# A change to a kernel

A Trainium2 kernel in raw Bass. Each change is traced through the code before it is run; then its result is given, and at the end why.

## The inputs

From the reference program:

~~~python
D_MODEL = 1024
BATCH = 1
SEQ = 512
DEPTH = 1
N_META = 16
ATT_HEADS = 4
ATT_HEAD_DIM = 64
ATT_V_DIM = 2 * ATT_HEAD_DIM
REC_HEADS = 4
REC_DK = 128
REC_DV = 128
ATT_WIDTH = ATT_HEADS * ATT_V_DIM
REC_WIDTH = REC_HEADS * REC_DV
MIX_WIDTH = ATT_WIDTH + REC_WIDTH
COL_SIZES = (
    ATT_HEADS * 2 * ATT_HEAD_DIM,
    ATT_HEADS * 2 * ATT_HEAD_DIM,
    ATT_WIDTH,
    REC_HEADS * REC_DK,
    REC_HEADS * REC_DK,
    REC_WIDTH,
    REC_WIDTH,
)
IN_COLS = sum(COL_SIZES)
SPLIT_POINTS = tuple(int(v) for v in np.cumsum(COL_SIZES)[:-1])
Q_BLOCK = 128
REC_CHUNK = 64
ROPE_THETA = 10000.0
PEER_HEADS = 8
PEER_QUERY_DIM = 256
N_KEYS = 128
N_EXPERTS = N_KEYS * N_KEYS
PEER_TOPK = 16
PEER_BLOCK = 128
EPS = 1e-6
DEPTH_2 = 4
N_MIXERS = 3
EXPAND = 2
D_INNER = EXPAND * D_MODEL
POOL_WINDOWS = (2, 4, 8, 16)
N_POOL_GROUPS = len(POOL_WINDOWS)
POOL_GROUP = D_INNER // N_POOL_GROUPS
CONV_WIDTH = 3
N_HEADS = 16
QK_NOPE_DIM = 128
QK_ROPE_DIM = 64
Q_LORA_RANK = 384
def setup_inputs(seed=0):
    out = dict(first_inputs(seed))
    for name, value in second_inputs(seed + 1).items():
        if name != "x":
            out[name + "_2"] = value
    return out
def setup_inputs(seed=0):
    import zlib
    import numpy as np
    out = dict(_drawn_inputs(seed))
    spreads = {}
    factors = {'diff_lambda_k2': 4.173,
     'pool_norm_2': 2.777,
     'pool_scale_2': 3.941,
     'conv_norm_2': 2.79,
     'mla_norm_2': 8.0,
     'mla_q_norm_2': 8.0,
     'mla_kv_norm_2': 8.0,
     'final_norm_2': 2.795}
    for name, (base, spread) in spreads.items():
        noise = np.random.default_rng([zlib.crc32(name.encode()), seed]).standard_normal(out[name].shape)
        drawn = base * np.exp(spread * noise) if base else spread * noise
        out[name] = __import__('jax').numpy.asarray(drawn.astype(out[name].dtype))
    for name, factor in factors.items():
        out[name] = (out[name] * factor).astype(out[name].dtype)
    return out
~~~

## The kernel

This version passes the check below. Parts that the changes do not touch are left out, as marked.

~~~python
import math
from contextlib import ExitStack
import numpy as np
import concourse.bass as bass
from concourse import mybir
F32 = mybir.dt.float32
F32R = mybir.dt.float32r
BF16 = mybir.dt.bfloat16
PARTS = 3
BATCH = 8
PAIRED = 8
I32 = mybir.dt.int32
U32 = mybir.dt.uint32
ALU = mybir.AluOpType
ACT = mybir.ActivationFunctionType
AX_X = mybir.AxisListType.X
P = 128
D = 1024
KD = D // P
T = 512
TT = T // P
M = 16
TM = T + M
TH = T // 2
EPS = 1e-6
BIG_NEG = -1e30
HEADS = 4
LAM_INIT = 0.8 - 0.6 * math.exp(-0.3 * 0)
GLA_LEVELS = 7
PEER_HEADS = 8
TOPK = 16
WHOLE, PART = 3, 4
CANDS = WHOLE * TOPK + (TOPK - WHOLE) * PART
KEYS = 128
SLOTS = PEER_HEADS * TOPK
DI = 2048
KI = DI // P
WINDOWS = (2, 4, 8, 16)
MLA_HEADS = 16
QL, KL = 3, 2
MLA_SCALE = (128 + 64) ** -0.5
COLUMNS = 53200
# ... lines 43 to 51 stand in the diff
KEPT = 8
SLAB = 8 * P
_FIRST = (("aq", 4), ("ak", 4), ("rf", 4), ("av", 4), ("rq", 4), ("ri", 4), ("rg", 4), ("wo", 8), ("wq", 16), ("sk", 2))
_SECOND = (("pin0", 32), ("pgrp0", 8), ("pout0", 16), ("cin", 64), ("cout", 16),
           ("mlat", 6), ("mz", 16), ("mqr", 3), ("mhead", 14), ("mout", 16),
           ("pin1", 32), ("pgrp1", 8), ("pout1", 16))
def _starts(parts, at):
    out = {}
    for name, n in parts:
        out[name] = at
        at += n
    return out, at
SLAB_AT, N_FIRST = _starts(_FIRST, 0)
U_AT = N_FIRST
_second_at, _end = _starts(_SECOND, N_FIRST + KEYS)
SLAB_AT.update(_second_at)
N_SECOND = _end - N_FIRST - KEYS
BY_VECTOR = ("aq", "rg", "pin0", "pgrp0", "pout0", "cin", "cout", "pin1", "pgrp1", "pout1")
def _low_counts():
    n, counts, vector = [0, 0], {}, set()
    for name, start, size in [(x, SLAB_AT[x], k) for x, k in _FIRST] + [("u", U_AT, KEYS)] + [(x, SLAB_AT[x], k) for x, k in _SECOND]:
        if name == "sk":
            continue
        who = name in BY_VECTOR
        for slab in range(start, start + size):
            by_vector = (who and not (name in ("pin0", "cin", "pin1") and slab < start + 7) or
                         name == "ri" and slab == start + 3 or
                         name == "u" and slab >= start + AHEAD * TT)
            n[by_vector] += 1
            counts[slab] = n[by_vector]
            if by_vector:
                vector.add(slab)
    return counts, vector
LOW_N, VECTOR_SLABS = _low_counts()
TILE_AT, N_TILES = _starts(
    (("aq", 4), ("ak", 4), ("rf", 4), ("av", 5), ("rq", 4), ("ri", 5), ("rg", 4), ("wo", 8), ("wq", 16), ("sk", 16),
     ("hid", KEYS), ("pin0", 32), ("pgrp0", 16), ("pout0", 8), ("cin", 64), ("cout", 8),
     ("mlat", 6), ("mz", 16), ("mqr", 8), ("mhead", 48), ("mout", 8),
     ("pin1", 32), ("pgrp1", 16), ("pout1", 8)), 0)
PAIRS = MLA_HEADS // 2
STEPS = PAIRS * TT
def _head_tiles():
    tiles = [("q", 0), ("k", 0), ("q", 1), ("k", 1)] + [("v", t) for t in range(TT)]
    at_step = {}
    for p in range(PAIRS):
        for n in range(TT):
            new = []
            if n < 2 and p + 1 < PAIRS:
                new = [("q", 2 * p + 2 + n), ("k", 2 * p + 2 + n)]
            elif n >= 2 and p // 2 + 1 < MLA_HEADS // 4:
                new = [("v", (p // 2 + 1) * TT + 2 * (p % 2) + n - 2)]
            at_step[TT * p + n] = list(range(len(tiles), len(tiles) + len(new)))
            tiles += new
    return tiles, at_step
HEAD_TILES, HEAD_TILES_AT = _head_tiles()
HEAD_TILE_N = {tile: j for j, tile in enumerate(HEAD_TILES)}
def _weight_places(tile):
    x, i = tile
    if x == "v":
        return [("v", i // TT, k) for k in range(KL)]
    first = (QL + KL) * i + (QL if x == "k" else 0)
    return [("w", w // 8, w % 8) for w in range(first, first + (QL if x == "q" else KL))]
def _head_slabs():
    order, last = [], {}
    for j, tile in enumerate(HEAD_TILES):
        for kind, i, _ in _weight_places(tile):
            if (kind, i) not in order:
                order.append((kind, i))
            last[order.index((kind, i))] = j
    return order, last
HEAD_SLABS, HEAD_SLAB_LAST = _head_slabs()
def _high_at_step():
    step_of = {j: step for step, tiles in HEAD_TILES_AT.items() for j in tiles}
    out, step = {}, 0
    for x in range(RING, len(HEAD_SLABS) + RING):
        step = max(step + 1 if x > RING else 0, step_of.get(HEAD_SLAB_LAST[x - RING], -1) + 1)
        out[step] = x
    return out
HIGH_AT_STEP = _high_at_step()
def _out_order():
# ... lines 132 to 222 left out
    def wait(self, n=None):
# ... lines 224 to 230 left out
def build(nc, a):
    with ExitStack() as ctx:
# ... lines 233 to 360 left out
        sc = [region(f"scores{tt}", 16, P) for tt in range(TT)]
# ... lines 362 to 471 left out
        whr = sem("slab_hi_ready")
        split = sem("slab_split")
        split_v_ = sem("slab_split_by_vector")
# ... lines 475 to 606 left out
        def _(sp):
# ... lines 608 to 613 left out
            def layer(name, n, first=True):
# ... lines 615 to 631 left out
                if turns > 1:
                    with sp.Fori(0, turns) as i:
# ... lines 634 to 671 left out
            with sp.Fori(0, AHEAD * TT // 4) as i:
# ... lines 673 to 686 left out
            for t in range(TD // STAGE):
                for r in range(PER_STAGE):
                    next_u(AHEAD * TT + PER_STAGE * t + r)
# ... lines 690 to 693 left out
                if t == 0:
                    sp.wait_ge(p_tc, 1 + GT)
# ... lines 696 to 748 left out
        def _(pool):
# ... lines 750 to 755 left out
            def split_slabs(s0, n):
                with pool.Fori(0, n // RING) as i:
# ... lines 758 to 789 left out
            split_slabs(U_AT + 16, AHEAD * TT - 16)
# ... lines 791 to 802 left out
        def _(pe):
# ... lines 804 to 912 left out
            def project8(name, n, x=(xh, xlo), between=None, fresh=None, done_tiles=0):
# ... lines 914 to 928 left out
                if done_tiles:
                    for r in range(done_tiles - 4, 4):
                        tiles(r, 1, None, 4)
                    with pe.Fori(0, (n - 8) // 4) as i:
# ... lines 933 to 940 left out
                if n - first >= 4 and (fresh or n > 4):
                    with pe.Fori(0, (n - first) // 4) as i:
# ... lines 943 to 957 left out
            def project16(name, x, ready, base=0):
                s0, t0 = SLAB_AT[name], TILE_AT[name]
                with pe.Fori(0, 2) as i:
# ... lines 961 to 1012 left out
            def scores(n):
                h, i = divmod(n, TT)
# ... lines 1015 to 1047 left out
            def weigh(n):
                h, i = divmod(n, TT)
# ... lines 1050 to 1111 left out
            pe.wait_ge(g_k, HEADS + 1)
            for n in range(TT):
                for h in range(HEADS):
                    if n == 0:
                        left, right = kdT[0:M, h, TT, :], ri[0:M, TT, h * P:(h + 1) * P]
                    else:
                        left, right = kdT[:, h, n - 1, :], ri[:, n - 1, h * P:(h + 1) * P]
                    mm = pe.matmul(psB[:, n, h * P:(h + 1) * P], left, right, start=True, stop=True)
                mm.then_inc(g_u, 1)
            pe.wait_ge(g_s, 1)
            sum_heads(0, 0)
            pe.wait_ge(out_, TILE_AT["rg"] + 4)
            pe.wait_ge(a_oc, HEADS)
            pe.wait_ge(g_s, TT)
            pe.wait_ge(g_q, 1)
            for h in range(HEADS):
                for c in range(TT):
                    o = psA[:, h, c * P:(c + 1) * P]
                    pe.matmul(o, ri[:, c, h * P:(h + 1) * P], pairT[:, h, c * P:(c + 1) * P], start=True, stop=False)
                    mm = pe.matmul(o, state[:, c, h, :], qd[:, h, c * P:(c + 1) * P], start=False, stop=True)
                mm.then_inc(g_o, 1)
            s0, t0 = SLAB_AT["wo"], TILE_AT["wo"]
            def attention_half(k):
                pe.wait_ge(m_h, k + 1)
                for r in range(4):
                    product(pe, psA[:, (t0 + r) % RING, :], pick(slab(s0 + r), k), pick((xh, mixed_lo), k), k == 0, False)
            pe.wait_ge(h_f, 1)
            for h in range(HEADS - 1):
                spread_factor(h, h + 1)
            pe.wait_ge(h_ms, 1)
            sum_heads(HEADS, 0)
            pe.wait_ge(m_h, 1)
            spread_factor(HEADS - 1, 1)
            for r in range(4):
                slab_in(pe, s0 + r)
            pe.wait_ge(n_m, HEADS)
            attention_half(0)
            attention_half(1)
            pe.wait_ge(h_f, 2)
            pe.wait_ge(h_ms, 2)
            for h in range(HEADS):
                pe.wait_ge(m_h, (2, 3, 3, 4)[h])
                spread_factor(h, (h + 2) % TT)
            attention_half(2)
            attention_half(3)
            for r in range(4):
                for k in range(HEADS, 8):
                    pe.wait_ge(m_h, k + 1)
                    mm = product(pe, psA[:, (t0 + r) % RING, :], pick(slab(s0 + r), k), pick((xh, mixed_lo), k), False, k == 7)
                mm.then_inc(done, 1)
            for r in range(4, 8):
                slab_in(pe, s0 + r)
                bank = free_bank(t0 + r)
                for k in range(8):
                    mm = product(pe, bank, pick(slab(s0 + r), k), pick((xh, mixed_lo), k), k == 0, k == 7)
                mm.then_inc(done, 1)
            first_tiles("ffn")
            project8("wq", 16, fresh=(xnr, NORM_AT["ffn"]), done_tiles=6)
            for s in (SLAB_AT["sk"], SLAB_AT["sk"] + 1):
                pe.wait_ge(loaded[s % RING], 16 * (s // RING + 1))
            pe.wait_ge(out_, TILE_AT["wq"] + 16)
            t0 = TILE_AT["sk"]
            for q in range(TT):
                tt = (q + GT) % TT
                for b in range(4):
                    bank = free_bank(t0 + 4 * q + b)
                    for c in range(4):
                        hp = 4 * b + c
                        w = slot[(SLAB_AT["sk"] + hp // 8) % RING][:, hp % 8, :]
                        mm = pe.matmul(bank[:, c * P:(c + 1) * P], qp[:, hp, tt * P:(tt + 1) * P], w, start=True, stop=True)
                    mm.then_inc(done, 1)
            for k in range(KD):
                o = psB[:, 2 + k // 4, k % 4 * P:(k % 4 + 1) * P]
                pe.matmul(o, xh[:, k, TD:T].bitcast(F32), ident, start=True, stop=False)
                mm = pe.matmul(o, xlo[:, k, TD:T].bitcast(F32), ident, start=False, stop=True)
            mm.then_inc(p_tp, 1)
            def ahead_tile(u, i=None, per=4):
                t = TILE_AT["hid"] + u
                slab_in(pe, U_AT + u, i, per)
                bank = free_bank(t, i, per)
# ... lines 1192 to 1206 stand in the diff
                b = psB[:, tt % 2, :]
# ... lines 1208 to 1213 stand in the diff
                    pe.wait_ge(p_oh, n + 1)
                    if n >= 4:
                        pe.wait_ge(p_st, n - 3)
                    for u in range(4):
                        for part in range(PARTS):
                            mm = pe.matmul(psB[:, q, u * P:(u + 1) * P], oneI[:, q // 2, part, 2 * (q % 2) + u // 2, :, u % 2],
                                           oneJ[:, 2 * q + u // 2, :, u % 2], start=part == 0, stop=part == PARTS - 1)
                    mm.then_inc(p_om, 1)
                    for u in range(n * PER_STAGE // 16, (n + 1) * PER_STAGE // 16):
                        ahead_tile(AHEAD * TT + u)
            ahead_tile(AHEAD * TT - 1)
            pe.wait_ge(p_tc, 1 + GT)
            for t in range(0, TD // STAGE, 2):
                spots(STAGE // 4 * t)
            for u in range(KEYS - TAIL, KEYS):
                ahead_tile(u)
            def out_bank(d):
                return psA[:, d, :] if d < 4 else psB[:, d - 4, :]
            def spread(g, gi=None, first=False):
                b, c = g % 2, g % 3
                for r in range(4):
                    pe.wait_ge(p_w, at(4 * g + r + 1, gi, 24))
                    pe.wait_ge(p_vs, at(4 * g + r + 1, gi, 24))
                    for d in range(KD):
                        mm = product(pe, out_bank(d)[:, 0:TD], pick((vhi[b], vlo[b]), r, slice(d * P, (d + 1) * P)),
                                     (ghi[c][:, :, r, :], glo[c][:, r, :]), first and r == 0, False)
                    mm.then_inc(p_y, 1)
            def spread_last(g):
                b, c = g % 2, g % 3
                pe.wait_ge(p_w, 4 * g + 4)
                pe.wait_ge(p_vs, 4 * g + 4)
                for d in range(KD):
                    for r in range(4):
                        product(pe, out_bank(d)[:, 0:TD], pick((vhi[b], vlo[b]), r, slice(d * P, (d + 1) * P)),
                                (ghi[c][:, :, r, :], glo[c][:, r, :]), False, r == 3)
                    if d == 0:
                        pe.wait_ge(r_use, 2 * SLOTS + 1)
                    pe.transpose(out_bank(d)[:, TD:T], y_sum[0][:, d * P:(d + 1) * P], ident).then_inc(p_yd, 1)
            pe.wait_ge(p_st, TD // 4)
            pe.wait_ge(out_, TILE_AT["hid"] + KEYS)
            spread(0, first=True)
            with pe.Fori(0, 5) as i:
                for g in range(1, 7):
                    spread(g, i)
            spread_last(GROUPS - 1)
            def pool_layer(j):
                first_tiles(f"pool{j}")
                project8(f"pin{j}", 32, fresh=(xnr, NORM_AT[f"pool{j}"]), done_tiles=4)
                pe.wait_ge(u_p, 16 * (j + 1))
                name = f"pgrp{j}"
                s0, t0 = SLAB_AT[name], TILE_AT[name]
                with pe.Fori(0, 2) as i:
                    for r in range(4):
                        slab_in(pe, s0 + r, i)
                        for half in range(2):
                            t = 2 * r + half
                            bank = free_bank(t0 + t, i, 8)
                            for k in range(4):
                                x = tuple(v[:, bass.ds(i * 8 + (t // 4 * 4 + k), 1), :].rearrange("p o n -> p (o n)")
                                          for v in (pooledh, pooled))
                                mm = product(pe, bank, pick(slab(s0 + r), 4 * half + k), x, k == 0, k == 3)
                            mm.then_inc(done, 1)
                if j == 0:
                    project16("pout0", (xx, zb_lo), z_h)
            pool_layer(0)
            first_tiles("conv")
            project8("cin", 64, fresh=(xnr, NORM_AT["conv"]), done_tiles=4)
            project16("cout", (yh, yb), c_y)
            first_tiles("mla")
            def norm_keys(r):
                if r == 0:
                    norm("kvlat")
            project8("mz", 16, between=norm_keys, fresh=(xnr, NORM_AT["mla"]))
            pe.wait_ge(out_, TILE_AT["mlat"] + 6)
            pe.wait_ge(xnr, NORM_AT["kvlat"] + KL)
            pe.matmul(psB[:, 2, :], rot, lat[:, QL + KL, :], start=True, stop=True).then_inc(s_perm, 1)
            s0, t0 = SLAB_AT["mqr"], TILE_AT["mqr"]
            def rotate_queries(t):
                pe.wait_ge(out_, t0 + t + 1)
                pe.wait_ge(s_rope, 2 * HEADS + max(t, 1))
# ... lines 1294 to 1319 left out
            def mla_scores(s):
                p, n = divmod(s, TT)
# ... lines 1322 to 1346 left out
            def mla_weigh(s):
                p, n = divmod(s, TT)
# ... lines 1349 to 1387 left out
            for s in range(STEPS):
                p, n = divmod(s, TT)
# ... lines 1390 to 1452 left out
        def _(act):
# ... lines 1454 to 1647 left out
            for n in range(HEADS * TT):
                h, i = divmod(n, TT)
# ... lines 1650 to 1677 left out
                    elif (name, r) == ("ri", TT):
                        for x in range(RING):
                            slab_high(SLAB_AT["rg"] + x)
                    elif name == "rg":
                        slab_high(SLAB_AT["wo"] + r)
                if n == 3:
                    act.wait_ge(out_, TILE_AT["rq"] + 4)
                    act.activation(q_rec, q_rec, ACT.Silu).then_inc(g_qs, 1)
                if n == FIRST_LEVEL + GLA_LEVELS + 2:
                    take_keys(0)
                    take_keys(1)
                    act.activation(el[:, :, 0:TT], cum[:, :, P - 1:T:P], ACT.Exp).then_inc(g_x, 1)
                    act.wait_ge(g_c, 2 * GLA_LEVELS)
                    act.activation(qd, cum[:, :, 0:T], ACT.Exp).then_inc(g_x, 1)
                    act.wait_ge(g_c, G_COPIES)
                    act.wait_ge(a_oc, HEADS - 1)
                    for x in range(HEADS - 1):
                        act.activation(head_sq[x], mixed[:, x, :], ACT.Square).then_inc(h_sq, 1)
                if n == HEADS * TT - 1:
                    act.activation(head_sq[h], psA[:, 3, :], ACT.Square).then_inc(h_sq, 1)
            take_filler("rg", TT - 1)
            act.wait_ge(out_, TILE_AT["rg"] + 4)
            act.activation(gate, gate, ACT.Silu).then_inc(g_gs, 1)
            head_root_of(1)
            slab_high(SLAB_AT["wo"] + 3)
            act.wait_ge(h_su, 1)
            for h in range(HEADS):
                act.wait_ge(g_o, h + 1)
                act.activation(head_sq[h], psA[:, h, :], ACT.Square).then_inc(h_sq, 1)
            head_root_of(2)
            wo, wq = SLAB_AT["wo"], SLAB_AT["wq"]
            norm("ffn", ready=(out_, TILE_AT["wo"]),
                 during=[(wo + 4 + k,) for k in range(6)] + [(), ()], behind=(wq + 2, wq + 3),
                 takes=lambda r: take_scaled("ffn", qp[:, r, :], r))
            for r in (6, 7):
                take(qp[:, r, :], TILE_AT["wq"] + r)
                slab_high(wq + 4 + r)
            with act.Fori(0, 1) as i:
                for r in range(4):
                    take(qp[:, bass.ds(i * 4 + (8 + r), 1), :].rearrange("p o n -> p (o n)"), TILE_AT["wq"] + 8 + r, i, 4)
                    slab_high(wq + 12 + r, i)
            for r in range(12, 16):
                take(qp[:, r, :], TILE_AT["wq"] + r)
                if r >= 14:
                    slab_high(wq + 4 + r)
            def take_scores(q):
                for b in range(4):
                    take(sc[q][:, 4 * b:4 * b + 4, :].rearrange("p a b -> p (a b)"), TILE_AT["sk"] + 4 * q + b)
            def gate_exp(tt):
                act.wait_ge(p_ge, tt + 1)
                act.activation(gates, gates, ACT.Exp).then_inc(p_gx, 1)
            def take_slots(tt):
                act.wait_ge(p_tp, tt + 2)
                for x, dst in enumerate((it_, jt_, gt_)):
                    mm = act.activation(dst[:, tt * P:(tt + 1) * P], psB[:, tt % 2, x * P:(x + 1) * P], ACT.Copy)
                mm.then_inc(p_tc, 1)
            def ahead_high(u, i=None, per=4):
                if u < KEYS - RING:
                    slab_high(U_AT + RING + u, i, per)
            def ahead_gelu(u, i=None, per=4, high=True):
                t = TILE_AT["hid"] + u
                if u >= KEYS - KEPT:
                    act.wait_ge(done, t + 1)
                    kept = u - KEYS + KEPT
                    act.activation(ge[kept // 4][:, kept % 4, :], psA[:, t % RING, 0:TD], ACT.Gelu).then_inc(out_, 1)
                    ahead_high(u)
                    return
                if u >= 4:
                    act.wait_ge(p_hw[u % 4], at(16 * (u // 4), i, 4 * per))
                act.wait_ge(done, at(t + 1, i, per))
                act.activation(early[u % 4], psA[:, t % RING, 0:TD], ACT.Gelu).then_inc(out_, 1)
                if high:
                    ahead_high(u, i, per)
                act.wait_ge(out_, at(t + 1, i, per))
                dst = a["early"][u] if i is None else a["early"][bass.ds(i * 4 + u, 1)].rearrange("o p t -> (o p) t")
                act.dma_start(dst, early[u % 4]).then_inc(p_hw[u % 4], 16)
            for q in range(TT):
                take_scores(q)
            for u in (2, 3):
                slab_high(U_AT + u)
# ... lines 1758 to 1776 stand in the diff
            ahead_high(AHEAD * TT - 2)
            ahead_gelu(AHEAD * TT - 1)
            for t in range(TD // STAGE):
                if t >= 2:
                    act.wait_ge(p_gw[t % 2], 16 * PIECES * (t // 2))
                for c in range(STAGE // 4):
                    act.wait_ge(p_om, STAGE // 4 * t + c + 1)
                    act.activation(stage[t % 2].rearrange("p g r t -> p (g r) t")[:, :, 4 * c:4 * c + 4]
                                   .rearrange("p j t -> p t j"),
                                   psB[:, c % 4, :].rearrange("p (t j) -> p t j", j=P), ACT.Copy).then_inc(p_st, 1)
                    for x in range(c * PER_STAGE // 16, (c + 1) * PER_STAGE // 16):
                        ahead_gelu(AHEAD * TT + PER_STAGE * t + x)
            def v_high(g):
                b = g % 2
                for r in range(4):
                    act.wait_ge(p_v[r], 16 * (g + 1))
                    act.activation(vhi[b][:, r, :], vbuf[b][:, r, :], ACT.Copy).then_inc(p_vh, 1)
            def weight_high(g):
                b = g % 3
                for r in range(4):
                    act.wait_ge(p_gm, 4 * g + r + 1)
                    act.activation(ghi[b][:, :, r, :], ge[b][:, r, :].rearrange("p (t n) -> p t n", n=STAGE),
                                   ACT.Copy).then_inc(p_gh, 1)
            act.wait_ge(p_om, TD // 4)
            act.wait_ge(p_gw[0], TD // STAGE // 2 * PIECES * 16)
            for u in range(KEYS - TAIL, KEYS):
                if u == KEYS - 1:
                    weight_high(0)
                ahead_gelu(u)
                if u == KEYS - TAIL:
                    v_high(0)
            act.wait_ge(p_gw[1], TD // STAGE // 2 * PIECES * 16)
            for g in range(1, GROUPS):
                v_high(g)
                weight_high(g)
                if g == len(U_ROWS_AT):
                    act.wait_ge(r_use, SLOTS)
                    act.activation(row_w, row_hid, ACT.Gelu).then_inc(p_gx, 1)
            for r in range(RING):
                slab_high(SLAB_AT["pin0"] + r)
            def pairs(s0):
                return [(s0 + 2 * k + 4, s0 + 2 * k + 5) for k in range(7)] + [()]
            mout = SLAB_AT["mout"]
            rest_of_out = [(mout + 7, mout + 8), (mout + 9,), ()] + [(mout + x, mout + x + 1) for x in (10, 12, 14, 16)] + [()]
            def pool_layer(j):
                s0 = SLAB_AT[f"pin{j}"]
                t0 = TILE_AT[f"pin{j}"]
                def first(r):
                    if r % 2:
                        take_scaled(f"pool{j}", zb[:, r // 2, :], r, func=ACT.Silu)
                    else:
                        take_scaled(f"pool{j}", upad[:, r // 2, M:TM], r)
                norm(f"pool{j}", ready=(out_, TILE_AT["mout"]) if j else (p_ya, 0),
                     during=rest_of_out if j else (), behind=(s0 + 2, s0 + 3) if j else (), takes=first)
                def turn(m0, i):
                    for c in range(2):
                        if m0 or i is not None:
                            act.wait_ge(u_p, at(16 * j + m0 + c - 1, i, 2))
                        take(upad[:, c, M:TM], t0 + 2 * (m0 + c), i, 4)
                        slab_high(s0 + 2 * (m0 + c) + 4, i)
                        m = m0 + c if i is None else None
                        z = zb[:, m, :] if i is None else zb[:, bass.ds(i * 2 + m0 + c, 1), :].rearrange("p o n -> p (o n)")
                        take(z, t0 + 2 * (m0 + c) + 1, i, 4, func=ACT.Silu)
                        slab_high(s0 + 2 * (m0 + c) + 5, i)
                with act.Fori(0, 7) as i:
                    turn(2, i)
                for r in range(RING, 8 + RING):
                    slab_high(SLAB_AT[f"pgrp{j}"] + r)
            pool_layer(0)
            cin, mz0, lat0 = SLAB_AT["cin"], SLAB_AT["mz"], SLAB_AT["mlat"]
            norm("conv", ready=(out_, TILE_AT["pout0"]), during=pairs(cin - 16), behind=(cin + 2, cin + 3),
                 takes=lambda x: take_scaled("conv", cbuf[:, x, :], x, func=ACT.Silu if x == 3 else ACT.Copy))
            def conv_turn(m, i):
                if m:
                    act.wait_ge(c_y, at(m, i, 1))
                for x in range(4):
                    take(cbuf[:, x, :], TILE_AT["cin"] + 4 * m + x, i, 4, func=ACT.Silu if x == 3 else ACT.Copy)
                    slab_high(cin + 4 * m + x + 4, i)
            with act.Fori(0, 15) as i:
                conv_turn(1, i)
# ... lines 1857 to 1877 left out
            with act.Fori(0, 2) as i:
# ... lines 1879 to 1964 left out
        def _(dve):
# ... lines 1966 to 2360 left out
            def gate_parts(tt):
                c = slice(tt * P, tt * P + P)
                dve.wait_ge(p_tc, tt + 2)
                step(dve.tensor_copy(places16[:, 0, c], it_[:, c]))
                step(dve.tensor_copy(places16[:, 1, c], jt_[:, c]))
                def part(x):
                    return parts16[:, tt * P // BATCH:(tt + 1) * P // BATCH, x, :]
# ... lines 2368 to 2389 left out
            for q in range(TT):
# ... lines 2391 to 2448 left out
                if q == 0:
                    step(dve.tensor_tensor(row_gate.rearrange("p (h k) -> p h k", k=TOPK), gates, of_head, ALU.mult))
                    number_rows()
                    continue
# ... lines 2453 to 2470 left out
            def onehots():
                every = iota2.unsqueeze(1).to_broadcast([P, BATCH // 2, P, 2])
                for x in range(ROW_STEPS):
# ... lines 2474 to 2486 left out
                    for u in range(x * PER_STAGE * BATCH // STAGE, (x + 1) * PER_STAGE * BATCH // STAGE):
                        slab_low(U_AT + AHEAD * TT + u)
# ... lines 2489 to 2491 left out
                    if x == 1:
                        gate_parts(GT - 1)
# ... lines 2494 to 2548 left out
            def pool_layer(j):
# ... lines 2550 to 2585 left out
                for g in range(1, len(WINDOWS)):
                    with dve.Fori(0, 2) as i:
# ... lines 2588 to 2595 left out
                with dve.Fori(0, 2) as i:
# ... lines 2597 to 2655 left out
            with dve.Fori(0, 15) as i:
# ... lines 2657 to 2728 left out
            for s in range(STEPS):
                p, n = divmod(s, TT)
# ... lines 2731 to 2889 left out
~~~

## The check

Each version is built for the chip and then run in the instruction-level simulator with its race detector on. The run must end, and the outputs must be finite and agree with the reference within bounds. A version can fail by a data race, a semaphore race, a deadlock, NaN or inf, wrong values, a read of memory that it has not written, or a refusal by the build. The simulator fills memory that was never written with NaN and refuses most reads of bytes that still belong to an earlier tile. The race detector takes semaphore waits and drains, with what follows from them, as order. Queue order serves between TensorE's matmuls and transposes, except in the row-tile case below; on another engine it does not order a compute instruction's write after an earlier compute instruction's read, whatever the distance. It also counts as data races, when nothing orders them, two engines on one PSUM bank and 32-partition quadrant, reads included; two matmuls from different row tiles of one tiling mode into one bank and quadrant; and two Pool instructions in which different Q7 cores both read or both write the same 16 partitions, the cores being counted from each operand's start partition. A wait on an engine's compute instruction covers its earlier compute instructions. Most reads of SBUF or PSUM bytes last written under another tensor's name are refused, padding included.

## Change 1, to the kernel above

~~~diff
--- before.py
+++ after.py
@@ -43,9 +43,9 @@
 STAGE = 64
 GT = TT - 1
 TD = GT * P
-AHEAD = 12
+AHEAD = 13
 TURNS = (AHEAD - 1) // 4
-PER_STAGE = 12
+PER_STAGE = 11
 PIECES = 8
 TAIL = KEYS - AHEAD * TT - PER_STAGE * (TD // STAGE)
 RING = 4
@@ -1192,15 +1192,7 @@
                 for k in range(8):
                     mm = product(pe, bank[:, 0:TD], pick(slab(U_AT + u), k), pick((xh, xlo), k, slice(0, TD)), k == 0, k == 7)
                 mm.then_inc(done, 1)
-            for q in range(TT):
-                with pe.Fori(0, TURNS) as i:
-                    for r in range(4):
-                        ahead_tile(AHEAD * q + r, i)
-                for r in range(4 * TURNS, AHEAD - (q == TT - 1)):
-                    ahead_tile(AHEAD * q + r)
-                if q == 0:
-                    continue
-                tt = q - 1
+            def turn_slots(tt):
                 pe.wait_ge(p_x, tt + 1)
                 if tt >= 2:
                     pe.wait_ge(p_tc, tt)
@@ -1208,6 +1200,12 @@
                 pe.transpose(b[:, 0:P], sel[:, 0, :], ident)
                 pe.transpose(b[:, P:2 * P], sel[:, 1, :], ident)
                 pe.transpose(b[:, 2 * P:3 * P], gates.rearrange("p h k -> p (h k)"), ident).then_inc(p_tp, 1)
+            for u in range(AHEAD * TT - 1):
+                ahead_tile(u)
+                q, r = divmod(u + 1, AHEAD)
+                if q >= 2 and r == 4:
+                    turn_slots(q - 2)
+            turn_slots(GT - 1)
             def spots(n0):
                 for n in range(n0, n0 + STAGE // 2):
                     q = n % 4
@@ -1758,19 +1756,14 @@
             act.wait_ge(p_tp, 1)
             act.activation(xt, psB[:, 2:4, :].rearrange("p a b -> p (a b)"), ACT.Copy).then_inc(p_tc, 1)
             for q in range(TT):
-                if q == 0:
-                    for u in range(4 * TURNS):
-                        ahead_gelu(u)
-                else:
-                    with act.Fori(0, TURNS) as i:
-                        for r in range(4):
-                            ahead_gelu(AHEAD * q + r, i)
+                for r in range(4 * TURNS):
+                    ahead_gelu(AHEAD * q + r)
+                    if q >= 2 and r == 3:
+                        take_slots(q - 2)
                 gate_exp(q)
                 if q < TT - 1:
                     for r in range(4 * TURNS, AHEAD):
                         ahead_gelu(AHEAD * q + r)
-                    if q:
-                        take_slots(q - 1)
             for u in range(AHEAD * (TT - 1) + 4 * TURNS, AHEAD * TT - 1):
                 ahead_gelu(u, high=u < AHEAD * TT - 2)
             take_slots(GT - 1)
~~~

### Trace

1. The diff, hunk by hunk.
- Constants: `AHEAD` 12 to 13, `PER_STAGE` 12 to 11. Derived: `TURNS` = 12//4 = 3 (was 11//4 = 2), `AHEAD * TT` = 52 (was 48), `TAIL` = 128 - 52 - 66 = 10 (was 8). `LOW_N` and `VECTOR_SLABS` follow.
- TensorE, first part: the loop over q with its `Fori` goes; the transposes become `turn_slots(tt)`. It touches psB banks 0 and 1, `p_x`, `p_tc`, `p_tp`.
- TensorE, second part: a flat loop over 51 tiles calls `turn_slots` at chosen tiles.
- ScalarE: the loops of `ahead_gelu` are unrolled and `take_slots(q - 2)` moves to after r == 3. It touches `early`, `p_hw`, `out_`, and, through `ahead_high`, the slab halves and their counts.

2. Do the derived counts still cover the 128 key slabs? `sp.Fori(0, AHEAD * TT // 4)` has 13 trips exactly. `split_slabs(U_AT + 16, AHEAD * TT - 16)` has 36 slabs, 9 trips of four, so Pool's low halves end at u = 51. `LOW_N` gives u >= 52 to VectorE, and `slab_low(U_AT + AHEAD * TT + u)` starts at 52. These agree.

3. Does the staged part agree among engines? TensorE takes tiles n*11//16 to (n+1)*11//16 for n = 0 to 95. For n = 0 the range is 0 to 0, empty; for n = 1 it is 0 to 1; for n = 95 it is 65 to 66. The total is 66. ScalarE uses 11t + (c*11//16), and with n = 16t + c that is the same number, since 16t*11/16 is whole. VectorE steps by x*88//64 = x*11//8, and n = 2x + 1 ends at (x+1)*11//8, the same bound. The split agrees.

4. TensorE's transposes against ScalarE's copies. `divmod(u + 1, 13)` gives r == 4 at u = 13q + 3: u = 29 calls `turn_slots(0)`, u = 42 calls `turn_slots(1)`, and after u = 50 comes `turn_slots(2)`. ScalarE, at q = 2, r = 3, runs `ahead_gelu(29)` and then `take_slots(0)`; at q = 3 it runs 42 and then `take_slots(1)`; then `take_slots(2)`. `take_slots(tt)` waits `p_tp` >= tt + 2: values 2, 3, 4, after the 1 of the `xt` transposes. The orders match.

5. Is there a cycle through the gates? `turn_slots(0)` waits `p_x` >= 1. ScalarE does `gate_exp(1)` after u = 24, before 29, so that input does not wait on a later tile. `gate_exp(2)` comes after u = 37 and `turn_slots(1)` after 42; `gate_exp(3)` comes after u = 50, with `turn_slots(2)` after it. Bank reuse: `turn_slots(2)` writes bank 0 again behind `pe.wait_ge(p_tc, tt)` = 2, and `p_tc` is 1 from `xt` plus 1 from `take_slots(0)`. That line closes the bank conflict. VectorE's own waits on `gates` are left out.

6. Does ScalarE visit each u once? q = 0: 0 to 11, then 12. q = 1: 13 to 24, then 25. q = 2: 26 to 37, then 38. q = 3: `range(4 * TURNS)` is 12 values, so u = 39 to 50; the `AHEAD` remainder is skipped. Next is `range(AHEAD * (TT - 1) + 4 * TURNS, AHEAD * TT - 1)` = range(51, 51), empty. Then `take_slots(2)`, `ahead_high(50)`, `ahead_gelu(51)`. Every gelu comes once.

7. Does every slab's high half come once? Inside the q loop each `ahead_gelu(AHEAD * q + r)` has `high=True`. So u = 50 already ran `ahead_high(50)`, which is `slab_high(U_AT + 54)`. The printed line after `take_slots(GT - 1)` is `ahead_high(AHEAD * TT - 2)`, again `ahead_high(50)`. In the earlier version the q loop ended at 36 + 7 = 43 and the remainder loop was range(44, 47), with `high=u < AHEAD * TT - 2` false for 46, so the deferred call was the only one for that slab. Now the loop holding that exception is empty, and slab U_AT + 54 is split twice.

8. What does the second split touch? The body of `slab_high` is left out. By its uses it reads ring slot 108 % 4 = 0, writes that ring place's high half, and gives a completion count (`whr`, "slab_hi_ready"). The first call meets whatever VectorE needs for `slab_low(U_AT + 54)`: that falls in step x = 2 (22//8 = 2 to 33//8 = 4). At x == 1 VectorE runs `gate_parts(GT - 1)`, whose wait is `p_tc` >= 4, met by `take_slots(2)`. The repeated write comes after `take_slots(2)` on ScalarE, so VectorE's low split of slab 54 may read the high half while ScalarE rewrites it.

9. Could a wait hold the repeat in order? Its own wait concerns slab 54's load, already past. Consumers count `whr`; the first call's increment already meets the count meant for slab 54. Thereafter `whr` is one too high, so a consumer waiting for slab 55 passes on the repeated increment, before `ahead_gelu(51)` writes that high half. The same holds for each later slab. A surplus increment does not stop a `wait_ge`, so this place gives unordered access and not a hang.

10. The tail, briefly. `TAIL` is 10 and `KEPT` 8, so u = 118 and 119 go through `early` and 120 to 127 into `ge`; that is consistent. `v_high(0)` now follows `ahead_gelu(118)`, so high halves exist only through u = 122 when ScalarE waits on `p_v`. Should the load queue put v behind `next_u(123)`, which would need slab 123 split, that would be a cycle. The order of those loads is left out, so it stays open, and it would be met much later than step 7.

11. Weighing. The duplicate `slab_high(U_AT + 54)` follows from printed lines on every schedule; its surplus count and rewrite leave ScalarE unordered with VectorE, and perhaps with the loads and TensorE. The tail cycle is only possible and comes later. Wrong values could follow, but the race detector should report first. The forecast is a data race on the slab halves or ring slot near u = 54 and 55.

Verdict before the run: it fails with a data race (chance of passing: 6 in 100).

### Result

The version failed with a data race.

~~~text
RaceCondition: Single-core race (core 0)
READ(whi0_61) without proper synchronization with prior op WRITE(whi0_61) which is Activation instruction #450, but this READ is only synchronized with Activation instructions through #449.
Prior Instruction I-16398 : ACT Activation wait:S[slab0_loaded]>=448 out=[dt.float32r@whi0_61_set:[[1024, 128], [1, 1024]]] in=[dt.float32@slot0_53_set:[[1024, 128], [1, 1024]], 0, 1, 0] func=ActivationFunctionType.Copy  update:S[slab_hi_ready]++1
Current Instruction I-20575 : DVE TensorTensor wait:S[slab_hi_ready]>=107 out=[dt.float32r@wlo0_57_set:[[1024, 128], [1, 1024]]] in=[dt.float32@slot0_53_set:[[1024, 128], [1, 1024]], dt.float32@whi0_61_set:[[1024, 128], [1, 1024]]] op=AluOpType.subtract  update:S[slab_split_by_vector]++1
~~~

## Trying a fix

Step 7's repeat: Activation #450 waits `slab0_loaded` 448 = 16 * 28, so slab 108, `U_AT + 54`. VectorE's `slab_hi_ready` 107 counts its first split. Tile 50's high must be deferred in the new loop. Step 10's `v_high(0)` placement likely hides a cycle.

~~~diff
--- before.py
+++ after.py
@@ -1758,5 +1758,5 @@
             for q in range(TT):
                 for r in range(4 * TURNS):
-                    ahead_gelu(AHEAD * q + r)
+                    ahead_gelu(AHEAD * q + r, high=AHEAD * q + r < AHEAD * TT - 2)
                     if q >= 2 and r == 3:
                         take_slots(q - 2)
@@ -1797,5 +1797,5 @@
                     weight_high(0)
                 ahead_gelu(u)
-                if u == KEYS - TAIL:
+                if u == KEYS - KEPT:
                     v_high(0)
             act.wait_ge(p_gw[1], TD // STAGE // 2 * PIECES * 16)
~~~

Only the call after `take_slots(GT - 1)` now splits slab 108, so its write is number 107 and later counts agree. `v_high(0)` again follows tile 120, with highs through 124, as with `TAIL` 8. The remaining risk is left-out code: VectorE's tail could need the first value block earlier, or a stage bound may not suit 13 and 11. A pass is likelier than not. Chance of passing: 77 in 100.

The patched version passed the check.

The failing message and the pass bear out that the second high split of slab `U_AT + 54`, made because tile 50 no longer skipped its own, was the fault; the patched version was not run on a chip. The `high` hunk cures it. Moving `v_high(0)` from tile 118 to 120 guessed at left-out load order: it was not tested alone, no run showed the cycle, and it is not proven needed. It gives up starting the first value block's high parts two tiles earlier. No other printed place needs the mend.

## Why change 1 failed

The deciding rule comes from the message: a wait orders a reader only after the writes it covers. Before the change, the remainder loop's last tile met the `high` exception, so the deferred call was that slab's one high split.

A chip is exposed too: the repeat rewrites equal bytes while the slot is unchanged, but its extra `slab_hi_ready` lets the wait for slab 109 pass before that high half is written.

The trace in hindsight. The forecast before the failing run was right, and by the real cause. Steps 7 and 8 decided it and hold: the first found the repeat, the second foretold the reported pair.

Steps 8 and 9 inferred the body of `slab_high`, which is left out; the message confirms the slot-0 read, the high-half write and the `slab_hi_ready` increment. Step 9's early passing for slab 55 was not reported and goes with the duplicate. Step 10 rightly left a cycle through `p_v` open. The try called it likely, on the same left-out load order. The patched version keeps `TAIL` at 10 but moves `v_high(0)`, so its pass does not show whether the old place would have hung.

To carry over. When a constant moves the boundary between a main loop and a remainder loop, check that an exception held only in the remainder still meets its index, and that the deferred call it made room for does not become a second one with an extra semaphore increment.
